# Conditioned gMLP, feed-forward and grouped attention stack with streamed split weights

A Trainium2 kernel in Tile, and a series of changes to it. Each change is traced through the code, then its result is given.

One list, `self.items`, holds the streamed weight blocks and every modulation row in the order of use; `load_to` brings them into `raw` slots by DMA ahead of need. `step` turns a modulation row into one column of a `self.modr` tile with a VectorE multiply and accumulate, and splits half a weight block into a high part `wh` (ScalarE) and a low part `wl` (VectorE). `get` keeps four such pairs ready for the TensorE loops `gemm_a` and `gemm_b`, which accumulate three products per block in PSUM. Each block's place in the list, and the rate in `RATES`, fix which columns are traced as written before `modulation` or `gate` reads them; data dependencies on the tiles order the engines. The residual stays in `self.x` through the gMLP, the two feed-forward layers and the attention with its masked softmax.

## The inputs

The reference program's inputs, by name, type and shape:

~~~text
x: float32 [1, 256, 2048]
c: float32 [1, 2048]
mod_w: float32 [2, 2, 2048, 6144]
mod_b: float32 [2, 2, 6144]
norm_g: float32 [2, 2, 2048]
mlp_w1: float32 [2, 2048, 8192]
mlp_w2: float32 [2, 8192, 2048]
a_w_in: float32 [1, 2048, 8192]
a_b_in: float32 [1, 8192]
a_ln_g: float32 [1, 4096]
a_ln_b: float32 [1, 4096]
a_w_s: float32 [1, 16, 128, 128]
a_b_s: float32 [1, 16, 128]
a_w_out: float32 [1, 4096, 2048]
a_b_out: float32 [1, 2048]
kv_norm_g: float32 [2048]
kv_mod_w: float32 [2048, 4096]
kv_mod_b: float32 [4096]
w_kv: float32 [2048, 3072]
cmp_pos_k: float32 [32, 128]
cmp_w1_k: float32 [4096, 256]
cmp_w2_k: float32 [256, 128]
cmp_pos_v: float32 [32, 128]
cmp_w1_v: float32 [4096, 256]
cmp_w2_v: float32 [256, 128]
b_w_qg: float32 [1, 2048, 2096]
b_w_o: float32 [1, 2048, 2048]
final_g: float32 [2048]
~~~

## The kernel

This version passes the check below. Parts that the changes do not touch are left out, as marked.

~~~python
from contextlib import ExitStack
import numpy as np
import concourse.bass as bass
import concourse.tile as tile
from concourse import mybir
from concourse.masks import make_identity
F32 = mybir.dt.float32
F32R = mybir.dt.float32r
AF = mybir.ActivationFunctionType
ALU = mybir.AluOpType
AX = mybir.AxisListType
PSUM = bass.MemoryType.PSUM
D = 2048
T = 256
KT = D // 128
FF = 8192
GW = 4096
NG = 4
HG = 4
HD = 128
NCMP = 15
VECS = (
# ... lines 23 to 26 left out
LOW, HIGH = range(4), range(4, 8)
V_ORDER = [(LOW, 0), (HIGH, 0), (HIGH, 1), (LOW, 1), (LOW, 2), (HIGH, 2), (HIGH, 3), (LOW, 3)]
N_VEC = sum(n for _, n in VECS)
EPS = 1e-6
NEG = -1.0e30
def run(gen):
    for _ in gen:
        pass
def chain(*gens):
    for gen in gens:
        yield from gen
def interleave(main, side, n_main, n_side):
    done = 0
    for i, _ in enumerate(main):
        want = (i + 1) * n_side // n_main
        while done < want:
            if next(side, StopIteration) is StopIteration:
                done = n_side
                break
            done += 1
    for _ in side:
        pass
class Kernel:
    def __init__(self, tc, A, out):
        self.tc, self.nc, self.A, self.out = tc, tc.nc, A, out
    LOOK = 4
    AHEAD = 3
    PACE = 2
    RATES = [(32, 49, 1.0), (49, 92, 0.81), (100, 113, 1.0), (113, 220, 0.78), (228, 248, 0.8), (248, 277, 0.55), (284, 300, 1.0)]
    def build_stream(self):
        A = self.A
        def g(w, n, kq):
            return ("g", A[w][n, kq])
        def mods(name, js):
            return [("m", A[name][j], name, j) for j in js]
        def quarter(kq):
            return [m for k in range(4 * kq, 4 * kq + 4) for m in mods("mod_00", (k, KT + k))]
        self.items = quarter(0)
        head = [g("a_w_in", 8 + s, kq) for slabs, kq in V_ORDER for s in slabs]
        soon = quarter(1) + quarter(2) + quarter(3)
        for i, o in enumerate(head):
            self.items += [o] + soon[i:i + 1]
        order = []
        def gemm(w, ns, kqs):
            order.extend(g(w, n, kq) for n in ns for kq in kqs)
        def raw(which):
            return [("r", A["cw1_" + which][b], which, b) for b in range(4)]
        def ffn(l):
            for c in range(4):
                gemm(f"w1_{l}", range(4 * c, 4 * c + 4), range(4))
                gemm(f"w2_{l}", range(4), range(4 * c, 4 * c + 4))
        for c in range(2):
            gemm("a_w_in", range(4 * c, 4 * c + 4), range(4))
            gemm("a_w_out", range(4), range(4 * c, 4 * c + 4))
        ffn(0)
        gemm("w_kv", (0, 1), range(4))
        for n, which in ((2, "k"), (3, "v")):
            for kq, r in enumerate(raw(which)):
                gemm("w_kv", (n,), (kq,))
                order.append(r)
        gemm("w_kv", (4, 5), range(4))
        gemm("w_q", range(4), range(4))
        gemm("w_o", range(4), (0, 1))
        gemm("w_o", range(4), (2, 3))
        ffn(1)
        rest = (
            mods("mod_00", range(32, 48))
            + mods("mod_01", range(48))
            + mods("mod_kv", range(32))
            + mods("mod_10", range(48))
            + mods("mod_11", range(48))
        )
        n_blocks, n_rest, want = len(head), 0, 0.0
        for o in order:
            self.items.append(o)
            if o[0] == "g":
                n_blocks += 1
                want += next((r for a, b, r in self.RATES if a <= n_blocks < b), 0.0)
                upto = min(len(rest), int(want))
                self.items += rest[n_rest:upto]
                n_rest = upto
        assert n_rest == len(rest), n_rest
        self.loaded = {}
        self.n_loaded = 0
        self.n_done = 0
    def more_loads(self, ctx, name):
        self.extra.append(ctx.enter_context(self.tc.tile_pool(name=name, bufs=self.LOOK)))
    def less_loads(self):
        self.extra.clear()
    def load_to(self, n):
        nc = self.nc
        while self.n_loaded < min(n, len(self.items)):
            i = self.n_loaded
            more = len(self.extra) > 0 and i % 2 == 0
            raw = self.extra[0].tile([128, 2048], F32, name="raw") if more else self.raw.tile([128, 2048], F32, name="raw")
            nc.sync.dma_start(out=raw, in_=self.items[i][1])
            self.loaded[i] = raw
            self.n_loaded += 1
    def step_stream(self):
        with ExitStack() as after:
            for ins in self.fence:
                after.enter_context(self.tc.issue_after(ins))
            return self.step()
    def step(self):
        nc = self.nc
        if self.half is None:
            i = self.n_done
            self.load_to(i + self.LOOK * (2 if self.extra else 1))
            item, raw = self.items[i], self.loaded.pop(i)
            self.n_done += 1
            if item[0] == "r":
                self.on_raw(item[2], item[3], raw)
                return "r"
            if item[0] == "m":
                _, _, name, j = item
                with ExitStack() as after:
                    for ins in self.splits[-self.PACE:][:1]:
                        after.enter_context(self.tc.issue_after(ins))
                    nc.vector.scalar_tensor_tensor(
                        out=raw, in0=raw, scalar=1.0, in1=self.cond, op0=ALU.mult, op1=ALU.mult,
                        accum_out=self.modr[name][:, j:j + 1],
                    )
                return "m"
            src, self.half = raw[:, 0:1024], raw[:, 1024:2048]
        else:
            src, self.half = self.half, None
        wh = self.wsp.tile([128, 2, 512], F32R, name="wh")
        wl = self.wsp.tile([128, 2, 512], F32R, name="wl")
        nc.scalar.copy(out=wh.rearrange("p k n -> p (k n)"), in_=src)
        self.splits.append(nc.vector.tensor_sub(
            out=wl.rearrange("p k n -> p (k n)"), in0=src, in1=wh.rearrange("p k n -> p (k n)").bitcast(F32)
        ).ins)
        self.ready.append((wh, wl))
        return "g"
    def get(self, ahead=AHEAD):
        while len(self.ready) <= ahead and (self.half is not None or self.n_done < len(self.items)):
            self.step_stream()
        return self.ready.pop(0)
    def gemm_b(self, hh, hl, n_kq, evac, drain=False):
        nc = self.nc
        ps = [self.acc.tile([128, 2, T], F32, name="acc") for _ in range(2)]
        def mm(wh, wl, f, k, kk):
            o = ps[f // 2][:, f % 2, :]
            fs = slice(f * 128, (f + 1) * 128)
            first = kk == 0 and f % 2 == 0
            last = kk == n_kq * 4 - 1
            nc.tensor.matmul(o, wh[:, k, fs], hh[kk], start=first, stop=False, skip_group_check=True)
            nc.tensor.matmul(o, wl[:, k, fs], hh[kk], start=False, stop=False, skip_group_check=True)
            nc.tensor.matmul(o, wh[:, k, fs], hl[kk], start=False, stop=last, skip_group_check=True)
        for half in range(2 * n_kq):
            self.norm_until(2 * half + 4)
# ... lines 178 to 184 left out
            else:
                for pair in range(2):
# ... lines 187 to 190 left out
                    yield
    def block_a(self, ps, hh, hl, half, start, stop):
        nc = self.nc
        wh, wl = self.get()
        for tb in range(2):
            ts_ = slice(tb * 128, (tb + 1) * 128)
            for k in range(2):
                kk = half * 2 + k
                nc.tensor.matmul(ps[tb], hh[kk][:, ts_], wh[:, k], start=start and k == 0, stop=False)
                nc.tensor.matmul(ps[tb], hh[kk][:, ts_], wl[:, k], start=False, stop=False)
                nc.tensor.matmul(ps[tb], hl[kk][:, ts_], wh[:, k], start=False, stop=stop and k == 1)
            yield tb
    def gemm_a(self, hh, hl, evac):
        ps = [self.acc.tile([128, 512], F32, name="acc") for _ in range(2)]
        for half in range(8):
            for tb in self.block_a(ps, hh, hl, half, half == 0, half == 7):
                if half == 7:
                    evac(tb, ps[tb])
                yield
    def square_sum(self, pair):
        nc = self.nc
        sq = self.tmp.tile([128, 2, T], F32, name="sq", tag="t2k")
        nc.scalar.activation(out=sq, in_=self.x[:, 2 * pair:2 * pair + 2, :], func=AF.Square)
        if pair == 0:
            nc.vector.tensor_add(out=self.ssq, in0=sq[:, 0], in1=sq[:, 1])
        else:
            nc.vector.tensor_add(out=self.ssq, in0=self.ssq, in1=sq[:, 0])
            return nc.vector.tensor_add(out=self.ssq, in0=self.ssq, in1=sq[:, 1]).ins
    def rms(self):
        nc = self.nc
        ms = self.aux.tile([128, 512], F32, name="aux")
        parts = [self.ssq] + self.tail
        self.tail = []
        for i, p in enumerate(parts):
            for tb in range(2):
                nc.tensor.matmul(
                    ms[:, tb:tb + 1], p[:, tb * 128:(tb + 1) * 128], self.mean[:, 0:1],
                    start=i == 0 and tb == 0, stop=i == len(parts) - 1, skip_group_check=True,
                )
        sd = self.tmp.tile([128, 2], F32, name="sd")
        nc.scalar.activation(out=sd, in_=ms[:, 0:2], func=AF.Sqrt, bias=self.eps)
        nc.vector.reciprocal(out=sd, in_=sd)
        rb = self.aux.tile([128, 512], F32, name="aux")
        for tb in range(2):
            nc.tensor.matmul(
                rb[:, tb * 128:(tb + 1) * 128], sd[:, tb:tb + 1].to_broadcast([128, 128]), self.ident, start=True, stop=True
            )
        return rb[:, 0:T]
    def normed(self, rb, g, s, hh, hl, ks=range(KT)):
        nc = self.nc
        for k in ks:
            h = self.hp.tile([128, T], F32R, name=f"hh{k}")
            l = self.hp.tile([128, T], F32R, name=f"hl{k}")
            t = self.tmp.tile([128, T], F32, name="ht", tag="t2k")
            nc.vector.scalar_tensor_tensor(
                out=t, in0=rb, scalar=g[:, k:k + 1], in1=self.x[:, k, :], op0=ALU.mult, op1=ALU.mult
            )
            hi = nc.scalar.activation(out=h, in_=t, func=AF.Identity, bias=s[:, k:k + 1]).ins
            lo = nc.vector.scalar_tensor_tensor(
                out=l, in0=t, scalar=s[:, k:k + 1], in1=h.bitcast(F32), op0=ALU.add, op1=ALU.subtract
            ).ins
            self.last_norm = (hi, lo)
            hh.append(h)
            hl.append(l)
    def modulation(self, name, g, k0=0, k1=KT):
        nc = self.nc
        m, b, gs = self.modr[name], self.modb[name], self.modg[name]
        for o in (0, KT):
            nc.vector.tensor_add(out=m[:, o + k0:o + k1], in0=m[:, o + k0:o + k1], in1=b[:, o + k0:o + k1])
        nc.vector.scalar_tensor_tensor(
            out=gs[:, k0:k1], in0=m[:, KT + k0:KT + k1], scalar=1.0, in1=g[:, k0:k1], op0=ALU.add, op1=ALU.mult
        )
        return gs, m[:, 0:KT]
    def gate(self, name):
        nc = self.nc
        m = self.modr[name]
        nc.vector.tensor_add(out=m[:, 32:48], in0=m[:, 32:48], in1=self.modb[name][:, 32:48])
        return m[:, 32:48]
    def add_gated(self, gate, n, pair, ps, last):
# ... lines 270 to 278 left out
        elif last:
            sq = self.tmp.tile([128, 2, T], F32, name="sq", tag="t2k")
# ... lines 281 to 284 left out
    def split(self, src, hi, lo):
        nc = self.nc
        nc.scalar.copy(out=hi, in_=src)
        nc.vector.tensor_sub(out=lo, in0=src, in1=hi.bitcast(F32))
    def slab_tiles(self):
        h = self.chp.tile([128, 4, T], F32R, name="ch")
        l = self.chp.tile([128, 4, T], F32R, name="cl")
        return h, l
    def chunk_out(self, slabs, gate, last):
        hh = [h[:, k, :] for h, _ in slabs for k in range(4)]
        hl = [l[:, k, :] for _, l in slabs for k in range(4)]
        for n in range(4):
            end = last and n == 3
            if end:
                self.tc.keep_in_program_order(self.nc.scalar.preload_act_table(AF.Sqrt))
            yield from self.gemm_b(
                hh, hl, len(slabs), lambda pair, ps, n=n: self.add_gated(gate, n, pair, ps, last), end
            )
    def run(self):
        with ExitStack() as ctx:
            self.body(ctx)
    def body(self, ctx):
        tc, nc, A = self.tc, self.nc, self.A
        pool = lambda name, bufs, **kw: ctx.enter_context(tc.tile_pool(name=name, bufs=bufs, **kw))
        self.const = pool("const", 1)
        self.raw = pool("raw", 4)
        self.wsp = pool("wsp", 4)
        self.hp = pool("hp", 1)
        self.tmp = pool("tmp", 4)
        self.acc = pool("acc", 4, space=PSUM)
        self.aux = pool("aux", 4, space=PSUM)
        const = self.const
        self.ready, self.tail, self.half, self.extra, self.splits = [], [], None, [], []
        self.n_normed, self.fence = KT, ()
        self.build_stream()
        self.ones = const.tile([128, 128], F32, name="ones")
        nc.vector.memset(self.ones, 1.0)
        self.eps = const.tile([128, 1], F32, name="eps")
        nc.vector.memset(self.eps, EPS)
        self.mean = const.tile([128, 1], F32, name="mean")
        nc.vector.memset(self.mean, 1.0 / D)
        self.cond = const.tile([128, D], F32, name="cond")
        self.x = const.tile([128, KT, T], F32, name="x")
        self.ssq = const.tile([128, T], F32, name="ssq")
        vecs = const.tile([128, N_VEC], F32, name="vecs")
        gctx, vctx = ExitStack(), ExitStack()
        vp = gctx.enter_context(tc.tile_pool(name="vp", bufs=1))
        vq = vctx.enter_context(tc.tile_pool(name="vq", bufs=1))
        c = self.raw.tile([128, 2048], F32, name="raw")[0:1, :]
        nc.sync.dma_start(out=c, in_=A["c"])
        bv = vq.tile([128, 1024], F32, name="bv")
        nc.sync.dma_start(out=bv[0:128:32], in_=A["b_v"])
        self.load_to(2)
        for q in range(4):
            nc.scalar.dma_start(out=self.x[:, 4 * q:4 * q + 4, :], in_=A["x"][:, 4 * q:4 * q + 4, :])
        nc.scalar.dma_start(out=vecs, in_=A["vecs"])
        nc.scalar.activation(out=c, in_=c, func=AF.Silu)
        for q in range(4):
            cp = self.acc.tile([128, 512], F32, name="acc")
            nc.tensor.matmul(cp, self.ones[0:1, :], c[:, q * 512:(q + 1) * 512], start=True, stop=True)
            nc.scalar.copy(out=self.cond[:, q * 512:(q + 1) * 512], in_=cp)
        self.tc.keep_in_program_order(nc.scalar.preload_act_table(AF.Sqrt))
        self.modb, self.modr, self.modg = {}, {}, {}
        at = 0
        v = {}
        for name, n in VECS:
            v[name] = vecs[:, at:at + n]
            at += n
        for name in ("mod_00", "mod_01", "mod_kv", "mod_10", "mod_11"):
            self.modb[name] = v["b" + name]
            self.modr[name] = const.tile([128, 48], F32, name="r" + name)
            self.modg[name] = const.tile([128, 16], F32, name="g" + name)
        self.ident = const.tile([128, 128], F32, name="ident")
        make_identity(nc, self.ident)
        for pair in range(8):
            self.fence = (self.square_sum(pair),)
        self.more_loads(vctx, "more")
        with gctx:
            self.gmlp(v, vp, bv, vctx)
        hh, hl = self.next_norm("mod_01", v["g_01"])
        with ExitStack() as fctx:
            self.ffn(fctx, 0, hh, hl, "mod_01")
        with ExitStack() as actx:
            self.attention(actx, v)
        hh, hl = self.next_norm("mod_11", v["g_11"])
        with ExitStack() as fctx:
            self.ffn(fctx, 1, hh, hl, "mod_11")
        rb = self.rms()
        for k in range(KT):
            nc.vector.scalar_tensor_tensor(
                out=self.x[:, k, :], in0=rb, scalar=v["g_fin"][:, k:k + 1], in1=self.x[:, k, :],
                op0=ALU.mult, op1=ALU.mult,
            )
            if k % 4 == 3:
                nc.sync.dma_start(out=self.out[:, k - 3:k + 1, :], in_=self.x[:, k - 3:k + 1, :])
    def next_norm(self, mod, g, keep=None):
        hh, hl = [], []
        g, s = self.modulation(mod, g)
        rb = self.rms()
        if keep is not None:
            self.nc.scalar.copy(out=keep, in_=rb)
        self.todo = iter([lambda k=k: self.normed(rb, g, s, hh, hl, (k,)) for k in range(KT)])
        self.n_normed = 0
        self.norm_until(2)
        self.fence = self.last_norm
        return hh, hl
    def norm_until(self, n):
        while self.n_normed < min(n, KT):
            next(self.todo)()
            self.n_normed += 1
    def ffn(self, ctx, l, hh, hl, mod):
        nc = self.nc
        gate = None
        self.chp = ctx.enter_context(self.tc.tile_pool(name=f"chp{l}", bufs=4))
        self.more_loads(ctx, f"more{l}")
        for c in range(4):
            if c == 3:
                self.less_loads()
            slabs = []
            for _ in range(4):
                ch, cl = self.slab_tiles()
                slabs.append((ch, cl))
                def relu2(pair, ps, ch=ch, cl=cl):
                    r = self.tmp.tile([128, 2, T], F32, name="r", tag="t2k")
                    f = slice(pair * 2, pair * 2 + 2)
                    nc.scalar.activation(out=r, in_=ps, func=AF.Relu)
                    nc.scalar.activation(out=r, in_=r, func=AF.Square)
                    self.split(r, ch[:, f, :], cl[:, f, :])
                run(self.gemm_b(hh, hl, 4, relu2))
            if gate is None:
                gate = self.gate(mod)
            run(self.chunk_out(slabs, gate, c == 3))
    def gmlp(self, vec, vp, bv, vctx):
        tc, nc, A = self.tc, self.nc, self.A
        b_u, ln_g, ln_b, b_out = vec["b_u"], vec["ln_g"], vec["ln_b"], vec["b_out"]
        with ExitStack() as ctx:
            v = vp.tile([128, 2, GW], F32, name="v")
            stats = vp.tile([128, 2, 8, 6], F32, name="stats")
            rbs = self.tmp.tile([128, T], F32, name="rbs", bufs=1)
            nc.scalar.copy(out=rbs, in_=self.rms())
            for _ in range(8):
                assert self.step_stream() == "m"
            self.fence = ()
            hh, hl = [], []
            def norm_quarter(q):
                g, s = self.modulation("mod_00", vec["g_00"], 4 * q, 4 * q + 4)
                self.normed(rbs, g, s, hh, hl, range(4 * q, 4 * q + 4))
            def cols(n):
                return slice(n * 512, (n + 1) * 512)
            def open_acc(n, first):
                ps = [
                    (self.acc if n % 4 < 2 else self.aux).tile([128, 512], F32, name="acc" if n % 4 < 2 else "aux")
                    for _ in range(2)
                ]
                if first:
                    p, c = n // 2 * 32, n % 2 * 512
                    for tb in range(2):
                        nc.tensor.matmul(ps[tb], self.ones[p:p + 1, :], bv[p:p + 1, c:c + 512], start=True, stop=False)
                return ps
            def close_acc(n, tb, ps, first, last):
                o = v[:, tb, cols(n)]
                if first:
                    nc.scalar.copy(out=o, in_=ps)
                else:
                    nc.vector.tensor_add(out=o, in0=ps, in1=o)
                if last:
                    nc.scalar.activation(out=o, in_=o, func=AF.Gelu_apprx_tanh)
                    nc.vector.bn_stats(out=stats[:, tb, n, :], in_=o)
            open_, fresh, normed, seen = {}, {}, 0, set()
            for at, (slabs, kq) in enumerate(V_ORDER):
# ... lines 455 to 460 left out
                for n in slabs:
# ... lines 462 to 468 left out
                    if keep:
                        open_[n] = ps
                        if opened:
                            fresh[n] = first
                    else:
                        for tb in range(2):
                            close_acc(n, tb, ps[tb], first if opened else fresh[n], kq == 3)
                    seen.add(n)
            vctx.close()
            vs = ctx.enter_context(tc.tile_pool(name="vs", bufs=2))
            self.chp = ctx.enter_context(tc.tile_pool(name="chp", bufs=4))
            mv = vp.tile([128, 2, 2], F32, name="mv")
            rs = vp.tile([128, 2], F32, name="rs")
            def layer_norm():
                for tb in range(2):
                    nc.vector.bn_aggr(out=mv[:, tb, :], in_=stats[:, tb, :, :])
                nc.scalar.activation(out=rs, in_=mv[:, :, 1], func=AF.Sqrt, bias=self.eps)
                nc.vector.reciprocal(out=rs, in_=rs)
                nc.vector.scalar_tensor_tensor(
                    out=mv[:, :, 0], in0=mv[:, :, 0], scalar=-1.0, in1=rs, op0=ALU.mult, op1=ALU.mult
                )
            def normalise(n):
                for tb in range(2):
                    o = v[:, tb, n * 512:(n + 1) * 512]
                    nc.scalar.activation(
                        out=o, in_=o, func=AF.Identity, scale=rs[:, tb:tb + 1], bias=mv[:, tb, 0:1]
                    )
            def mix_weights(g):
                w = vs.tile([128, 128], F32, name="ws")
                nc.scalar.dma_start(out=w, in_=A["w_s"][:, g, :])
                nc.gpsimd.affine_select(
                    out=w, in_=w, pattern=[[1, 128]], base=0, channel_multiplier=-1, compare_op=ALU.is_ge, fill=0.0
                )
                bs = vs.tile([128, 128], F32, name="bs")
                src = A["b_s"][g:g + 1, :]
                nc.scalar.dma_start(out=bs, in_=bass.AP(tensor=src.tensor, offset=src.offset, ap=[[0, 128], [1, 128]]))
                rp = self.aux.tile([128, 512], F32, name="aux")
                nc.tensor.matmul(rp[:, 0:128], self.ones, w, start=True, stop=True)
                return w, bs, rp
            gate = None
            gb = vp.tile([128, 16], F32, name="gb")
            for c in range(2):
                slabs = []
                for n in range(4 * c, 4 * c + 4):
                    ch, cl = self.slab_tiles()
                    slabs.append((ch, cl))
                    def mix(pair, ps, n=n, ch=ch, cl=cl):
                        g = n * 2 + pair
                        w, bs, rp = mix_weights(g)
                        u = self.tmp.tile([128, 2, T], F32, name="u", tag="t2k")
                        mp = self.aux.tile([128, 2, 2, 128], F32, name="aux")
                        for ff in range(2):
# ... lines 521 to 528 left out
                            t = vs.tile([128, 128], F32, name="t")
# ... lines 530 to 532 left out
                            m = vs.tile([128, 2, 128], F32, name="m")
# ... lines 534 to 547 left out
                if gate is None:
                    gate = self.gate("mod_00")
                    nc.vector.tensor_mul(out=gb, in0=gate, in1=b_out)
                    for k in range(KT):
                        nc.scalar.activation(
                            out=self.x[:, k, :], in_=self.x[:, k, :], func=AF.Identity, bias=gb[:, k:k + 1]
                        )
                run(self.chunk_out(slabs, gate, c == 1))
    def attention(self, ctx, vec):
        tc, nc, A = self.tc, self.nc, self.A
        ap = ctx.enter_context(tc.tile_pool(name="ap", bufs=1))
        tabs = {}
        for name in ("cos_k", "sin_k", "cos_q", "sin_q"):
            tabs[name] = ap.tile([128, T], F32, name=name)
            nc.scalar.dma_start(out=tabs[name], in_=A[name])
        kT = ap.tile([128, NG, 2, T], F32, name="kT")
        V = ap.tile([128, 2, 2, 512], F32, name="V")
        kcT = ap.tile([128, NG * NCMP], F32, name="kcT")
        vcT = ap.tile([128, NG, 128], F32, name="vcT")
        nc.gpsimd.memset(vcT, 0.0)
        gates = ap.tile([128, 2, 48], F32, name="gates")
        rbs = self.tmp.tile([128, T], F32, name="rbs", bufs=1)
        mask = ap.tile([128, 2, 128], F32, name="mask")
        mask01 = ap.tile([128, 2, NCMP], F32, name="mask01")
        maskc = ap.tile([128, 2, NCMP], F32, name="maskc")
        wgh = ap.tile([128, KT, 48], F32R, name="wgh")
        wgl = ap.tile([128, KT, 48], F32R, name="wgl")
        cmp_scope = ExitStack()
        cm = cmp_scope.enter_context(tc.tile_pool(name="cm", bufs=1))
        small = {}
# ... lines 578 to 580 left out
        ):
            small[name] = cm.tile(shape, F32, name=name)
            nc.scalar.dma_start(out=small[name], in_=A[name])
        nc.gpsimd.memset(mask, 0.0)
        nc.gpsimd.affine_select(
            out=mask[:, 1, :], in_=mask[:, 1, :], pattern=[[-1, 128]], base=0, channel_multiplier=1, compare_op=ALU.is_ge, fill=NEG
        )
        nc.gpsimd.memset(mask01, 1.0)
        nc.gpsimd.memset(maskc, 0.0)
        for m, fill in ((mask01, 0.0), (maskc, NEG)):
            nc.gpsimd.affine_select(
                out=m, in_=m, pattern=[[128, 2], [-16, NCMP]], base=-31, channel_multiplier=1,
                compare_op=ALU.is_ge, fill=fill,
            )
        hh, hl = self.next_norm("mod_kv", vec["g_kv"], rbs)
        def rope(ps, out, cos, sin):
            sw = self.tmp.tile([128, 2, T], F32, name="sw", tag="t2k")
            nc.scalar.copy(out=sw[0:64], in_=ps[64:128])
            nc.scalar.copy(out=sw[64:128], in_=ps[0:64])
            t = self.tmp.tile([128, 2, T], F32, name="rt", tag="t2k")
            nc.vector.tensor_mul(out=t, in0=ps, in1=cos[:, None, :].to_broadcast([128, 2, T]))
            nc.vector.tensor_mul(out=sw, in0=sw, in1=sin[:, None, :].to_broadcast([128, 2, T]))
            nc.vector.tensor_add(out=out, in0=t, in1=sw)
        kc = cm.tile([128, NG, T], F32, name="kc")
        vc = cm.tile([128, NG, T], F32, name="vc")
        hid, kps, hps = {}, {}, {}
        def blocks(which, src):
            kps[which] = kp = cm.tile([128, 32, NG, NCMP], F32, name="kp" + which)
            view = src.rearrange("d g (b p) -> d p g b", p=16)
            pos = small["pos_" + which]
            for h in range(2):
                for q in range(4):
                    p0 = h * 16 + q * 4
                    nc.vector.tensor_tensor(
                        out=kp[:, p0:p0 + 4], in0=view[:, q * 4:q * 4 + 4, :, h:h + NCMP],
                        in1=pos[:, p0:p0 + 4, None, None].to_broadcast([128, 4, NG, NCMP]), op=ALU.add,
                    )
        def cmp_layer1(which, b, raw):
            if b == 0:
                hps[which] = self.aux.tile([128, 2, 256], F32, name="aux")
# ... lines 621 to 629 left out
            if b == 3:
                hid[which] = cm.tile([128, 2, NG * NCMP], F32, name="hid" + which)
                nc.scalar.activation(out=hid[which], in_=hp[:, :, 0:NG * NCMP], func=AF.Gelu_apprx_tanh)
        def cmp_layer2():
            op = self.aux.tile([128, 512], F32, name="aux")
# ... lines 635 to 637 left out
            op = self.aux.tile([128, NG, 128], F32, name="aux")
# ... lines 639 to 647 left out
        kc = cm.tile([128, NG, T], F32, name="kc")
        vc = cm.tile([128, NG, T], F32, name="vc")
# ... lines 650 to 653 left out
        blocks("v", vc)
        def k_slab(br):
            return self.gemm_b(hh, hl, 4, lambda pair, ps: rope(
                ps, kT[:, 2 * pair:2 * pair + 2, br, :], tabs["cos_k"], tabs["sin_k"]))
        def v_slab(br):
            return self.gemm_a(hh, hl, lambda tb, ps: nc.scalar.copy(out=V[:, br, tb, :], in_=ps))
        run(k_slab(0))
# ... lines 661 to 671 left out
        a2 = ctx.enter_context(tc.tile_pool(name="a2", bufs=2))
        def gate_step():
            gp = self.aux.tile([128, 512], F32, name="aux")
# ... lines 675 to 680 left out
            gs = self.tmp.tile([128, T], F32, name="gs", tag="t2k")
            nc.scalar.copy(out=gs[0:48], in_=o)
            yield
            gt = self.aux.tile([128, 512], F32, name="aux")
# ... lines 685 to 695 left out
        def q_slab(g):
            qs[g] = a2.tile([128, HG, T], F32, name="q", bufs=3)
            yield from self.gemm_b(hh, hl, 4, lambda pair, ps: rope(
                ps, qs[g][:, 2 * pair:2 * pair + 2, :], tabs["cos_q"], tabs["sin_q"]))
        def attend(g):
            q = qs[g]
            if g < 2:
                oh = a2.tile([128, HG, T], F32R, name="oh")
                ol = a2.tile([128, HG, T], F32R, name="ol")
                os_[g] = [oh[:, h, :] for h in range(HG)], [ol[:, h, :] for h in range(HG)]
            else:
                os_[g] = tuple(
                    [self.hp.tile([128, T], F32R, name=f"{p}{(g - 2) * HG + h}") for h in range(HG)] for p in ("hh", "hl")
                )
            cp = self.aux.tile([128, 512], F32, name="aux")
            cs = cp[:, 0:2 * HG * 16].rearrange("p (t h n) -> p t h n", t=2, h=HG)[:, :, :, 0:NCMP]
            for h in range(HG):
                for tb in range(2):
                    nc.tensor.matmul(
                        cs[:, tb, h, :], q[:, h, tb * 128:(tb + 1) * 128], kcT[:, g * NCMP:(g + 1) * NCMP],
                        start=True, stop=True,
                    )
            yield
            pc = a2.tile([128, 2, HG, 32], F32, name="pc")
            nc.gpsimd.memset(pc, 0.0)
            e = a2.tile([128, 2 * HG, NCMP], F32, name="ce", bufs=1)
            st = a2.tile([128, 2 * HG, 2], F32, name="cst")
            for tb in range(2):
                nc.vector.tensor_tensor(
                    out=e[:, tb * HG:(tb + 1) * HG, :], in0=cs[:, tb],
                    in1=maskc[:, tb, None, :].to_broadcast([128, HG, NCMP]), op=ALU.add,
                )
            nc.vector.tensor_reduce(out=st[:, :, 0], in_=e, axis=AX.X, op=ALU.max)
            nc.vector.tensor_tensor(
                out=e, in0=e, in1=st[:, :, 0:1].to_broadcast([128, 2 * HG, NCMP]), op=ALU.subtract
            )
            nc.scalar.activation(out=e, in_=e, func=AF.Exp)
            for tb in range(2):
                nc.vector.tensor_tensor(
                    out=e[:, tb * HG:(tb + 1) * HG, :], in0=e[:, tb * HG:(tb + 1) * HG, :],
                    in1=mask01[:, tb, None, :].to_broadcast([128, HG, NCMP]), op=ALU.mult,
                )
            nc.vector.tensor_reduce(out=st[:, :, 0], in_=e, axis=AX.X, op=ALU.add)
            nc.vector.tensor_scalar(out=st[:, :, 0], in0=st[:, :, 0], scalar1=1e-30, scalar2=None, op0=ALU.max)
            nc.vector.reciprocal(out=st[:, :, 0], in_=st[:, :, 0])
# ... lines 741 to 749 left out
            ptp = self.aux.tile([128, 512], F32, name="aux")
            for tb in range(2):
                nc.tensor.transpose(
                    out=ptp[:, tb * 128:(tb + 1) * 128], in_=pc[:, tb].rearrange("p h n -> p (h n)"), identity=self.ident
                )
            pct = a2.tile([128, T], F32, name="pct", bufs=1)
            nc.scalar.copy(out=pct, in_=ptp[:, 0:T])
            yield
            P, op = {}, None
            def scores(h):
                sa = self.aux.tile([128, 2, T], F32, name="aux")
                sb = self.aux.tile([128, 2, T], F32, name="aux")
                nc.tensor.matmul(sb[:, :, 0:128], q[:, h, 0:128], kT[:, g, :, 0:128], start=True, stop=True)
                nc.tensor.matmul(sa, q[:, h, 128:256], kT[:, g, :, :], start=True, stop=True)
                st = a2.tile([128, 2, 2, 2], F32, name="st")
                p = a2.tile([128, 3, 2, 128], F32, name="p")
                P[h] = p, st
                for br in range(2):
                    for i, (o, m) in enumerate(((sb[:, br, 0:128], mask[:, 1, :]), (sa[:, br, :], mask.rearrange("p a b -> p (a b)")))):
                        nc.vector.tensor_tensor_reduce(
                            out=o, in0=o, in1=m, scale=-1.0, scalar=3.0e38, op0=ALU.add, op1=ALU.min,
                            accum_out=st[:, i, br, 0:1],
                        )
                for br in range(2):
                    nc.scalar.activation(
                        out=p[:, 0, br, :], in_=sb[:, br, 0:128], func=AF.Exp, scale=-1.0, bias=st[:, 0, br, 0:1],
                        accum_out=st[:, 0, br, 1:2],
                    )
                    nc.scalar.activation(
                        out=p[:, 1:3, br, :], in_=sa[:, br, :].rearrange("p (a b) -> p a b", a=2), func=AF.Exp,
                        scale=-1.0, bias=st[:, 1, br, 0:1], accum_out=st[:, 1, br, 1:2],
                    )
                nc.vector.tensor_scalar(out=st[:, :, :, 1], in0=st[:, :, :, 1], scalar1=1e-30, scalar2=None, op0=ALU.max)
                nc.vector.reciprocal(out=st[:, :, :, 1], in_=st[:, :, :, 1])
                nc.vector.tensor_mul(out=st[:, :, :, 1], in0=st[:, :, :, 1], in1=gv[:, :, g, h, 1:3])
                for br in range(2):
                    nc.scalar.mul(p[:, 0, br, :], p[:, 0, br, :], st[:, 0, br, 1:2])
                    nc.scalar.mul(p[:, 1:3, br, :], p[:, 1:3, br, :], st[:, 1, br, 1:2])
            def turn(h):
                p, _ = P.pop(h)
                ta = self.aux.tile([128, 2, 2, 128], F32, name="aux")
                tb_ = self.aux.tile([128, 2, T], F32, name="aux")
                for br in range(2):
                    nc.tensor.transpose(out=ta[:, br, 0, :], in_=p[:, 0, br, :], identity=self.ident)
                    nc.tensor.transpose(out=ta[:, br, 1, :], in_=p[:, 1, br, :], identity=self.ident)
                    nc.tensor.transpose(out=tb_[:, 0, br * 128:(br + 1) * 128], in_=p[:, 2, br, :], identity=self.ident)
                pa = a2.tile([128, 2, T], F32, name="pa")
                pb = a2.tile([128, 2, 128], F32, name="pb")
                nc.scalar.copy(out=pa.rearrange("p a b -> p (a b)"), in_=ta.rearrange("p a b c -> p (a b c)"))
                nc.vector.tensor_copy(out=pb.rearrange("p a b -> p (a b)"), in_=tb_[:, 0, :])
                return pa, pb
            def out(h, pa, pb, op):
                o = op[:, h % 2, :]
                for br in range(2):
                    nc.tensor.matmul(o, V[:, br, 0, g * 128:(g + 1) * 128], pa[:, br, :], start=br == 0, stop=False, skip_group_check=True)
                    nc.tensor.matmul(
                        o[:, 128:256], V[:, br, 1, g * 128:(g + 1) * 128], pb[:, br, :], start=False, stop=False,
                        skip_group_check=True,
                    )
                nc.tensor.matmul(
                    o, vcT[32 * h:32 * h + 32, g, :], pct[32 * h:32 * h + 32, :], start=False, stop=True,
                    skip_group_check=True,
                )
            scores(0)
            yield
            for h in range(HG):
# ... lines 816 to 820 left out
                if h % 2 == 0:
                    op = self.aux.tile([128, 2, T], F32, name="aux")
# ... lines 823 to 830 left out
        def o_chunk(groups, last):
            gate = self.gate("mod_10") if not last else self.modr["mod_10"][:, 32:48]
            hs = [t for g in groups for t in os_[g][0]]
            ls = [t for g in groups for t in os_[g][1]]
            for n in range(4):
                end = last and n == 3
                if end:
                    self.tc.keep_in_program_order(nc.scalar.preload_act_table(AF.Sqrt))
                yield from self.gemm_b(
                    hs, ls, 2, lambda pair, ps, n=n: self.add_gated(gate, n, pair, ps, last), end
                )
# ... lines 842 to 845 left out
def _blocks(w):
    k, n = w.shape
    return np.ascontiguousarray(w.reshape(k // 512, 4, 128, n // 512, 512).transpose(3, 0, 2, 1, 4)).reshape(
        n // 512, k // 512, 128, 2048
    )
def _mod_blocks(w):
    return np.ascontiguousarray(w.T).reshape(-1, 128, D)
def _vec(v):
    return np.ascontiguousarray(np.asarray(v).reshape(-1, 128).T)
def _rope_tables():
    half = HD // 2
    freqs = np.float32(10000.0) ** (-np.arange(half, dtype=np.float32) / np.float32(half))
    ang = np.arange(T, dtype=np.float32)[:, None] * freqs[None, :].astype(np.float32)
    cos, sin = np.cos(ang).T, np.sin(ang).T
    cos, sin = np.concatenate([cos, cos]), np.concatenate([-sin, sin])
    scale = np.float32(HD ** -0.5)
    return {"cos_k": cos, "sin_k": sin, "cos_q": cos * scale, "sin_q": sin * scale}
# ... lines 863 to 901 left out
def kernel(**inputs):
# ... lines 903 to 908 left out
    A = {
        n: nc.dram_tensor("in_" + n, v.shape, mybir.dt.from_np(v.dtype), kind="ExternalInput").ap()
        for n, v in arrays.items()
    }
    out = nc.dram_tensor("out_x", (128, KT, T), F32, kind="ExternalOutput").ap()
# ... lines 914 to 919 left out
~~~

## The check

Each version is built for the chip and then run in the instruction-level simulator with its race detector on. The run must end, and the outputs must be finite and agree with the reference within bounds. A version can fail by a data race (a PSUM bank conflict among them), a semaphore race, a deadlock, NaN or inf, wrong values, a read of memory that it has not written, or a refusal by the build. The simulator fills memory that was never written with NaN and refuses most reads of bytes that still belong to an earlier tile. Tile gives a tile its slot at its first write; tiles of one tag take their slots in the order in which the code first writes them, while other ready work may be reordered; a deadlock over slots is found when the kernel is built.

## Change 1, to the kernel above

~~~diff
--- before.py
+++ after.py
@@ -139,13 +139,10 @@
                 return "r"
             if item[0] == "m":
                 _, _, name, j = item
-                with ExitStack() as after:
-                    for ins in self.splits[-self.PACE:][:1]:
-                        after.enter_context(self.tc.issue_after(ins))
-                    nc.vector.scalar_tensor_tensor(
-                        out=raw, in0=raw, scalar=1.0, in1=self.cond, op0=ALU.mult, op1=ALU.mult,
-                        accum_out=self.modr[name][:, j:j + 1],
-                    )
+                nc.vector.scalar_tensor_tensor(
+                    out=raw, in0=raw, scalar=1.0, in1=self.cond, op0=ALU.mult, op1=ALU.mult,
+                    accum_out=self.modr[name][:, j:j + 1],
+                )
                 return "m"
             src, self.half = raw[:, 0:1024], raw[:, 1024:2048]
         else:
@@ -153,9 +150,9 @@
         wh = self.wsp.tile([128, 2, 512], F32R, name="wh")
         wl = self.wsp.tile([128, 2, 512], F32R, name="wl")
         nc.scalar.copy(out=wh.rearrange("p k n -> p (k n)"), in_=src)
-        self.splits.append(nc.vector.tensor_sub(
+        nc.vector.tensor_sub(
             out=wl.rearrange("p k n -> p (k n)"), in0=src, in1=wh.rearrange("p k n -> p (k n)").bitcast(F32)
-        ).ins)
+        )
         self.ready.append((wh, wl))
         return "g"
     def get(self, ahead=AHEAD):
~~~

The change drops the `issue_after` edge that held modulation multiplies behind an earlier `tensor_sub`, and stops recording those instructions in `self.splits`. Two things are to be checked: whether `raw`, `wh` and `wl` slots are still released without a cycle under any order the scheduler may choose, and whether every `accum_out` column of `self.modr` is still written before `modulation` or `gate` reads it.

The multiply writes `out=raw` in place and accumulates into a `self.modr` column in `const`, where each tile has a slot of its own, so it waits for no slot; its place relative to a `tensor_sub` only moves the moment a `raw` slot is freed. `load_to` reaches 4 items from item `i`, or 8 with `self.extra`, where even and odd items share two pools of 4. For its slot a load waits for users of lower items, of `c`, or of tiles in pools closed before it. `get` fills `self.ready` to 4 pairs against 4 `wsp` slots, so a fifth `wh` or `wl` waits for matmuls traced before it. Every wait points to a lower item or to earlier work, and no circle closes.

Each column read depends on the write traced before it, and `self.items` keeps its order. When the last half of block 48 is taken, the multiplies queued behind block 49 are traced: 16 + 0.81 gives the 16 columns of `gate("mod_00")`. `mod_01` has 50 against 48 at its norm and 64 against 64 at its gate. Before attention 147 cover the 144 through `mod_10`; `mod_11` has 179 against 176, then all 192.

Verdict: it passes the check.

Result: the version passed the check.

## Change 2, on top of change 1

~~~diff
--- before.py
+++ after.py
@@ -51,7 +51,6 @@
         self.tc, self.nc, self.A, self.out = tc, tc.nc, A, out
     LOOK = 4
     AHEAD = 3
-    PACE = 2
     RATES = [(32, 49, 1.0), (49, 92, 0.81), (100, 113, 1.0), (113, 220, 0.78), (228, 248, 0.8), (248, 277, 0.55), (284, 300, 1.0)]
     def build_stream(self):
         A = self.A
@@ -339,7 +338,7 @@
         for q in range(4):
             cp = self.acc.tile([128, 512], F32, name="acc")
             nc.tensor.matmul(cp, self.ones[0:1, :], c[:, q * 512:(q + 1) * 512], start=True, stop=True)
-            nc.scalar.copy(out=self.cond[:, q * 512:(q + 1) * 512], in_=cp)
+            nc.vector.tensor_copy(out=self.cond[:, q * 512:(q + 1) * 512], in_=cp)
         self.tc.keep_in_program_order(nc.scalar.preload_act_table(AF.Sqrt))
         self.modb, self.modr, self.modg = {}, {}, {}
         at = 0
@@ -354,7 +353,7 @@
         self.ident = const.tile([128, 128], F32, name="ident")
         make_identity(nc, self.ident)
         for pair in range(8):
-            self.fence = (self.square_sum(pair),)
+            self.square_sum(pair)
         self.more_loads(vctx, "more")
         with gctx:
             self.gmlp(v, vp, bv, vctx)
@@ -421,7 +420,6 @@
             nc.scalar.copy(out=rbs, in_=self.rms())
             for _ in range(8):
                 assert self.step_stream() == "m"
-            self.fence = ()
             hh, hl = [], []
             def norm_quarter(q):
                 g, s = self.modulation("mod_00", vec["g_00"], 4 * q, 4 * q + 4)
@@ -481,14 +479,11 @@
                     nc.vector.bn_aggr(out=mv[:, tb, :], in_=stats[:, tb, :, :])
                 nc.scalar.activation(out=rs, in_=mv[:, :, 1], func=AF.Sqrt, bias=self.eps)
                 nc.vector.reciprocal(out=rs, in_=rs)
-                nc.vector.scalar_tensor_tensor(
-                    out=mv[:, :, 0], in0=mv[:, :, 0], scalar=-1.0, in1=rs, op0=ALU.mult, op1=ALU.mult
-                )
             def normalise(n):
                 for tb in range(2):
                     o = v[:, tb, n * 512:(n + 1) * 512]
-                    nc.scalar.activation(
-                        out=o, in_=o, func=AF.Identity, scale=rs[:, tb:tb + 1], bias=mv[:, tb, 0:1]
+                    nc.vector.tensor_scalar(
+                        out=o, in0=o, scalar1=mv[:, tb, 0:1], scalar2=rs[:, tb:tb + 1], op0=ALU.subtract, op1=ALU.mult
                     )
             def mix_weights(g):
                 w = vs.tile([128, 128], F32, name="ws")
@@ -564,7 +559,7 @@
         nc.gpsimd.memset(vcT, 0.0)
         gates = ap.tile([128, 2, 48], F32, name="gates")
         rbs = self.tmp.tile([128, T], F32, name="rbs", bufs=1)
-        mask = ap.tile([128, 2, 128], F32, name="mask")
+        mask = ap.tile([128, 128], F32, name="mask")
         mask01 = ap.tile([128, 2, NCMP], F32, name="mask01")
         maskc = ap.tile([128, 2, NCMP], F32, name="maskc")
         wgh = ap.tile([128, KT, 48], F32R, name="wgh")
@@ -580,7 +575,7 @@
             nc.scalar.dma_start(out=small[name], in_=A[name])
         nc.gpsimd.memset(mask, 0.0)
         nc.gpsimd.affine_select(
-            out=mask[:, 1, :], in_=mask[:, 1, :], pattern=[[-1, 128]], base=0, channel_multiplier=1, compare_op=ALU.is_ge, fill=NEG
+            out=mask, in_=mask, pattern=[[-1, 128]], base=0, channel_multiplier=1, compare_op=ALU.is_ge, fill=NEG
         )
         nc.gpsimd.memset(mask01, 1.0)
         nc.gpsimd.memset(maskc, 0.0)
@@ -715,7 +710,7 @@
             yield
             pc = a2.tile([128, 2, HG, 32], F32, name="pc")
             nc.gpsimd.memset(pc, 0.0)
-            e = a2.tile([128, 2 * HG, NCMP], F32, name="ce", bufs=1)
+            e = a2.tile([128, 2 * HG, NCMP], F32, name="ce")
             st = a2.tile([128, 2 * HG, 2], F32, name="cst")
             for tb in range(2):
                 nc.vector.tensor_tensor(
@@ -761,27 +756,30 @@
                 st = a2.tile([128, 2, 2, 2], F32, name="st")
                 p = a2.tile([128, 3, 2, 128], F32, name="p")
                 P[h] = p, st
-                for br in range(2):
-                    for i, (o, m) in enumerate(((sb[:, br, 0:128], mask[:, 1, :]), (sa[:, br, :], mask.rearrange("p a b -> p (a b)")))):
-                        nc.vector.tensor_tensor_reduce(
-                            out=o, in0=o, in1=m, scale=-1.0, scalar=3.0e38, op0=ALU.add, op1=ALU.min,
-                            accum_out=st[:, i, br, 0:1],
-                        )
+                mb = mask[:, None, :].to_broadcast([128, 2, 128])
+                nc.vector.tensor_tensor(out=sb[:, :, 0:128], in0=sb[:, :, 0:128], in1=mb, op=ALU.add)
+                nc.vector.tensor_reduce(out=st[:, 0, :, 0], in_=sb[:, :, 0:128], axis=AX.X, op=ALU.max, negate=True)
+                nc.vector.tensor_tensor(out=sa[:, :, 128:256], in0=sa[:, :, 128:256], in1=mb, op=ALU.add)
+                nc.vector.tensor_reduce(out=st[:, 1, :, 0], in_=sa, axis=AX.X, op=ALU.max, negate=True)
                 for br in range(2):
                     nc.scalar.activation(
-                        out=p[:, 0, br, :], in_=sb[:, br, 0:128], func=AF.Exp, scale=-1.0, bias=st[:, 0, br, 0:1],
+                        out=p[:, 0, br, :], in_=sb[:, br, 0:128], func=AF.Exp, bias=st[:, 0, br, 0:1],
                         accum_out=st[:, 0, br, 1:2],
                     )
                     nc.scalar.activation(
                         out=p[:, 1:3, br, :], in_=sa[:, br, :].rearrange("p (a b) -> p a b", a=2), func=AF.Exp,
-                        scale=-1.0, bias=st[:, 1, br, 0:1], accum_out=st[:, 1, br, 1:2],
+                        bias=st[:, 1, br, 0:1], accum_out=st[:, 1, br, 1:2],
                     )
                 nc.vector.tensor_scalar(out=st[:, :, :, 1], in0=st[:, :, :, 1], scalar1=1e-30, scalar2=None, op0=ALU.max)
                 nc.vector.reciprocal(out=st[:, :, :, 1], in_=st[:, :, :, 1])
                 nc.vector.tensor_mul(out=st[:, :, :, 1], in0=st[:, :, :, 1], in1=gv[:, :, g, h, 1:3])
                 for br in range(2):
-                    nc.scalar.mul(p[:, 0, br, :], p[:, 0, br, :], st[:, 0, br, 1:2])
-                    nc.scalar.mul(p[:, 1:3, br, :], p[:, 1:3, br, :], st[:, 1, br, 1:2])
+                    nc.vector.tensor_scalar(
+                        out=p[:, 0, br, :], in0=p[:, 0, br, :], scalar1=st[:, 0, br, 1:2], scalar2=None, op0=ALU.mult
+                    )
+                    nc.vector.tensor_scalar(
+                        out=p[:, 1:3, br, :], in0=p[:, 1:3, br, :], scalar1=st[:, 1, br, 1:2], scalar2=None, op0=ALU.mult
+                    )
             def turn(h):
                 p, _ = P.pop(h)
                 ta = self.aux.tile([128, 2, 2, 128], F32, name="aux")
~~~

The change moves several copies and scalings to VectorE, drops the start-up fence, and rewrites the layer norm and the attention mask, maximum and exponential. Two things are to be checked: whether the scores in `sa` and `sb`, the bias in `st` and the `Exp` scale agree in sign, and whether `normalise` gets from `mv` and `rs` the operands its subtract and multiply need.

`op=ALU.add` leaves score plus `mask` in `sb[:, :, 0:128]` and `sa[:, :, 128:256]`; columns 0 to 127 of `sa` are earlier keys and need no mask. Both reductions take the maximum with `negate=True`, so `st` holds minus the maximum. Without a scale, `Exp` computes score plus mask minus maximum: no exponent exceeds 0, masked entries vanish, and the unmasked diagonal keeps each row's maximum an unmasked score.

`bn_aggr` leaves the mean in `mv[:, :, 0]` and the variance in `mv[:, :, 1]`; `rs` becomes 1/sqrt(variance + eps). With the product deleted, `mv[:, tb, 0:1]` is still the mean, so subtract then multiply gives (o − mean)·rs. Both scalars are F32, and the Trainium skill's page on DVE scalar operands asks that two pointer scalars share a dtype.

The fence held only ordering edges; the multiplies still depend on `self.cond` and their `raw` load. `mask` shrinks by 512 bytes per partition while the second `ce` slot adds 8 × 15 × 4 = 480, so the open pools need 32 bytes less.

Verdict: it passes the check.

Result: the version passed the check.

## Change 3, on top of change 2

~~~diff
--- before.py
+++ after.py
@@ -51,7 +51,7 @@
         self.tc, self.nc, self.A, self.out = tc, tc.nc, A, out
     LOOK = 4
     AHEAD = 3
-    RATES = [(32, 49, 1.0), (49, 92, 0.81), (100, 113, 1.0), (113, 220, 0.78), (228, 248, 0.8), (248, 277, 0.55), (284, 300, 1.0)]
+    RATES = [(32, 49, 1.0), (49, 92, 0.76), (100, 113, 1.0), (113, 220, 0.78), (228, 248, 0.8), (248, 277, 0.55), (284, 300, 1.0)]
     def build_stream(self):
         A = self.A
         def g(w, n, kq):
@@ -211,7 +211,7 @@
             nc.vector.tensor_add(out=self.ssq, in0=sq[:, 0], in1=sq[:, 1])
         else:
             nc.vector.tensor_add(out=self.ssq, in0=self.ssq, in1=sq[:, 0])
-            return nc.vector.tensor_add(out=self.ssq, in0=self.ssq, in1=sq[:, 1]).ins
+            nc.vector.tensor_add(out=self.ssq, in0=self.ssq, in1=sq[:, 1])
     def rms(self):
         nc = self.nc
         ms = self.aux.tile([128, 512], F32, name="aux")
@@ -310,7 +310,7 @@
         self.acc = pool("acc", 4, space=PSUM)
         self.aux = pool("aux", 4, space=PSUM)
         const = self.const
-        self.ready, self.tail, self.half, self.extra, self.splits = [], [], None, [], []
+        self.ready, self.tail, self.half, self.extra = [], [], None, []
         self.n_normed, self.fence = KT, ()
         self.build_stream()
         self.ones = const.tile([128, 128], F32, name="ones")
@@ -323,22 +323,18 @@
         self.x = const.tile([128, KT, T], F32, name="x")
         self.ssq = const.tile([128, T], F32, name="ssq")
         vecs = const.tile([128, N_VEC], F32, name="vecs")
-        gctx, vctx = ExitStack(), ExitStack()
-        vp = gctx.enter_context(tc.tile_pool(name="vp", bufs=1))
-        vq = vctx.enter_context(tc.tile_pool(name="vq", bufs=1))
-        c = self.raw.tile([128, 2048], F32, name="raw")[0:1, :]
-        nc.sync.dma_start(out=c, in_=A["c"])
-        bv = vq.tile([128, 1024], F32, name="bv")
-        nc.sync.dma_start(out=bv[0:128:32], in_=A["b_v"])
-        self.load_to(2)
-        for q in range(4):
-            nc.scalar.dma_start(out=self.x[:, 4 * q:4 * q + 4, :], in_=A["x"][:, 4 * q:4 * q + 4, :])
-        nc.scalar.dma_start(out=vecs, in_=A["vecs"])
-        nc.scalar.activation(out=c, in_=c, func=AF.Silu)
-        for q in range(4):
-            cp = self.acc.tile([128, 512], F32, name="acc")
-            nc.tensor.matmul(cp, self.ones[0:1, :], c[:, q * 512:(q + 1) * 512], start=True, stop=True)
-            nc.vector.tensor_copy(out=self.cond[:, q * 512:(q + 1) * 512], in_=cp)
+        with tc.tile_pool(name="first", bufs=1) as first:
+            c = first.tile([1, D], F32, name="c")
+            nc.sync.dma_start(out=c, in_=A["c"])
+            self.load_to(2)
+            for q in range(4):
+                nc.scalar.dma_start(out=self.x[:, 4 * q:4 * q + 4, :], in_=A["x"][:, 4 * q:4 * q + 4, :])
+            nc.scalar.dma_start(out=vecs, in_=A["vecs"])
+            nc.scalar.activation(out=c, in_=c, func=AF.Silu)
+            for q in range(4):
+                cp = self.acc.tile([128, 512], F32, name="acc")
+                nc.tensor.matmul(cp, self.ones[0:1, :], c[:, q * 512:(q + 1) * 512], start=True, stop=True)
+                nc.vector.tensor_copy(out=self.cond[:, q * 512:(q + 1) * 512], in_=cp)
         self.tc.keep_in_program_order(nc.scalar.preload_act_table(AF.Sqrt))
         self.modb, self.modr, self.modg = {}, {}, {}
         at = 0
@@ -353,10 +349,9 @@
         self.ident = const.tile([128, 128], F32, name="ident")
         make_identity(nc, self.ident)
         for pair in range(8):
+            assert self.step_stream() == "m"
             self.square_sum(pair)
-        self.more_loads(vctx, "more")
-        with gctx:
-            self.gmlp(v, vp, bv, vctx)
+        self.gmlp(v)
         hh, hl = self.next_norm("mod_01", v["g_01"])
         with ExitStack() as fctx:
             self.ffn(fctx, 0, hh, hl, "mod_01")
@@ -410,22 +405,26 @@
             if gate is None:
                 gate = self.gate(mod)
             run(self.chunk_out(slabs, gate, c == 3))
-    def gmlp(self, vec, vp, bv, vctx):
+    def gmlp(self, vec):
         tc, nc, A = self.tc, self.nc, self.A
         b_u, ln_g, ln_b, b_out = vec["b_u"], vec["ln_g"], vec["ln_b"], vec["b_out"]
         with ExitStack() as ctx:
+            vp = ctx.enter_context(tc.tile_pool(name="vp", bufs=1))
+            vctx = ExitStack()
+            vq = vctx.enter_context(tc.tile_pool(name="vq", bufs=1))
+            self.more_loads(vctx, "more")
             v = vp.tile([128, 2, GW], F32, name="v")
             stats = vp.tile([128, 2, 8, 6], F32, name="stats")
             rbs = self.tmp.tile([128, T], F32, name="rbs", bufs=1)
             nc.scalar.copy(out=rbs, in_=self.rms())
-            for _ in range(8):
-                assert self.step_stream() == "m"
             hh, hl = [], []
             def norm_quarter(q):
                 g, s = self.modulation("mod_00", vec["g_00"], 4 * q, 4 * q + 4)
                 self.normed(rbs, g, s, hh, hl, range(4 * q, 4 * q + 4))
             def cols(n):
                 return slice(n * 512, (n + 1) * 512)
+            bv = vq.tile([128, 1024], F32, name="bv")
+            nc.scalar.dma_start(out=bv[0:128:32], in_=A["b_v"])
             def open_acc(n, first):
                 ps = [
                     (self.acc if n % 4 < 2 else self.aux).tile([128, 512], F32, name="acc" if n % 4 < 2 else "aux")
~~~

The change lowers one rate in `RATES`, gives `c` its own pool, moves the `vp`, `vq` and `more` pools into `gmlp`, and steps the first eight stream items beside `square_sum`. Two things are to be checked: whether the stream has written every column of `modr` that each `gate` and `modulation` reads by then, and whether the moved pools open and close in nested order.

`rest` queues 16 columns of `mod_00`, then 48 of `mod_01`. Blocks 33 to 48 earn 16, and blocks 49 to 91 now earn 43 × 0.76 = 32.68: 48.68 in all. With `ahead` at `AHEAD`, `get` fills 4 pairs before it pops, so taking the last half of block n finishes the multiplies queued behind block n + 1. At `next_norm("mod_01")`, after block 96, 48 are traced, and columns 0 to 31 need 16 + 32 = 48.

In `ffn`, `gate = self.gate(mod)` follows the four `gemm_b` of chunk 0, blocks 97 to 112. Blocks 100 to 112 add 13 and block 113 adds 0.78: 62.46, so 62 are traced, 46 of them for `mod_01`. `gate` reads `m[:, 32:48]`, and nothing has written columns 46 and 47. `mod_11` falls short too, 191 of 192 at its gate, but the second `ffn` comes later.

`first` closes with its `with`. `vp` enters `ctx`; `vq` and `more` enter `vctx`, which closes before `vs` and `chp` open, so the pools nest. The gate still reads unwritten memory.

Verdict: it reads memory that it has not written, or goes out of bounds.

Result: the version read memory that it had not written, or went out of bounds.

~~~text
RuntimeError: Attempt to read data for sbuf tensor rmod_01_117 (id: 18) accessed memory that's partially uninitialized
~~~

## Change 4, to the kernel above

~~~diff
--- before.py
+++ after.py
@@ -424,7 +424,6 @@
             nc.scalar.copy(out=rbs, in_=self.rms())
             for _ in range(8):
                 assert self.step_stream() == "m"
-            self.fence = ()
             hh, hl = [], []
             def norm_quarter(q):
                 g, s = self.modulation("mod_00", vec["g_00"], 4 * q, 4 * q + 4)
@@ -777,14 +776,18 @@
                     )
                     nc.scalar.activation(
                         out=p[:, 1:3, br, :], in_=sa[:, br, :].rearrange("p (a b) -> p a b", a=2), func=AF.Exp,
-                        scale=-1.0, bias=st[:, 1, br, 0:1], accum_out=st[:, 1, br, 1:2],
+                        bias=st[:, 1, br, 0:1], accum_out=st[:, 1, br, 1:2],
                     )
                 nc.vector.tensor_scalar(out=st[:, :, :, 1], in0=st[:, :, :, 1], scalar1=1e-30, scalar2=None, op0=ALU.max)
                 nc.vector.reciprocal(out=st[:, :, :, 1], in_=st[:, :, :, 1])
                 nc.vector.tensor_mul(out=st[:, :, :, 1], in0=st[:, :, :, 1], in1=gv[:, :, g, h, 1:3])
                 for br in range(2):
-                    nc.scalar.mul(p[:, 0, br, :], p[:, 0, br, :], st[:, 0, br, 1:2])
-                    nc.scalar.mul(p[:, 1:3, br, :], p[:, 1:3, br, :], st[:, 1, br, 1:2])
+                    nc.vector.tensor_scalar(
+                        out=p[:, 0, br, :], in0=p[:, 0, br, :], scalar1=st[:, 0, br, 1:2], scalar2=None, op0=ALU.mult
+                    )
+                    nc.vector.tensor_scalar(
+                        out=p[:, 1:3, br, :], in0=p[:, 1:3, br, :], scalar1=st[:, 1, br, 1:2], scalar2=None, op0=ALU.mult
+                    )
             def turn(h):
                 p, _ = P.pop(h)
                 ta = self.aux.tile([128, 2, 2, 128], F32, name="aux")
~~~

The change leaves `self.fence` set after the first eight stream steps, removes `scale=-1.0` from the `Exp` over `sa`, and moves the scaling of `p` to VectorE. Two things are to be checked: whether the `Exp` over `sa` has the sign that `tensor_tensor_reduce` leaves in `sa` and `st`, and whether the edges from the retained fence form no cycle with later stream steps.

`tensor_tensor_reduce` adds score and mask, multiplies by `scale=-1.0` and keeps the minimum. `sa` therefore holds −(score + mask), and `st[:, 1, br, 0:1]` holds minus the row's maximum. An ACTIVATE computes func(scale·in + bias), as the Trainium skill's page on ScalarE activation LUTs states. The `Exp` over `sb` still has `scale=-1.0` and gives exp(score + mask − max). The `Exp` over `sa` now has scale 1: a masked entry, where `NEG` is −1.0e30, enters as +1.0e30 and overflows to infinity. In columns 128 to 255 of `sa`, 128 × 127 / 2 = 8,128 entries per branch are masked. The sums of rows 0 to 126 in `accum_out` become infinite, their reciprocals 0, and the moved scaling forms infinity times 0, which is NaN.

After the loop over `pair`, `self.fence` holds the last `tensor_add` of `square_sum`. That add waits on `self.x` and `tmp` slots, and every stream step is traced after it, so the retained edges run forward only and close no circle. The first `Exp` over `sa` already breaks the check.

Verdict: it produces NaN or inf.

Result: the version produced NaN or inf.

~~~text
NonfiniteError: dt.float32@aux_16543_set:[[512, 128], [1, 256]]_acted has 8149 nonfinite elements, 24.8687744140625%
~~~

## Change 5, on top of change 2

~~~diff
--- before.py
+++ after.py
@@ -211,7 +211,7 @@
             nc.vector.tensor_add(out=self.ssq, in0=sq[:, 0], in1=sq[:, 1])
         else:
             nc.vector.tensor_add(out=self.ssq, in0=self.ssq, in1=sq[:, 0])
-            return nc.vector.tensor_add(out=self.ssq, in0=self.ssq, in1=sq[:, 1]).ins
+            nc.vector.tensor_add(out=self.ssq, in0=self.ssq, in1=sq[:, 1])
     def rms(self):
         nc = self.nc
         ms = self.aux.tile([128, 512], F32, name="aux")
@@ -310,7 +310,7 @@
         self.acc = pool("acc", 4, space=PSUM)
         self.aux = pool("aux", 4, space=PSUM)
         const = self.const
-        self.ready, self.tail, self.half, self.extra, self.splits = [], [], None, [], []
+        self.ready, self.tail, self.half, self.extra = [], [], None, []
         self.n_normed, self.fence = KT, ()
         self.build_stream()
         self.ones = const.tile([128, 128], F32, name="ones")
@@ -768,18 +768,14 @@
                     )
                     nc.scalar.activation(
                         out=p[:, 1:3, br, :], in_=sa[:, br, :].rearrange("p (a b) -> p a b", a=2), func=AF.Exp,
-                        bias=st[:, 1, br, 0:1], accum_out=st[:, 1, br, 1:2],
+                        scale=-1.0, bias=st[:, 1, br, 0:1], accum_out=st[:, 1, br, 1:2],
                     )
                 nc.vector.tensor_scalar(out=st[:, :, :, 1], in0=st[:, :, :, 1], scalar1=1e-30, scalar2=None, op0=ALU.max)
                 nc.vector.reciprocal(out=st[:, :, :, 1], in_=st[:, :, :, 1])
                 nc.vector.tensor_mul(out=st[:, :, :, 1], in0=st[:, :, :, 1], in1=gv[:, :, g, h, 1:3])
                 for br in range(2):
-                    nc.vector.tensor_scalar(
-                        out=p[:, 0, br, :], in0=p[:, 0, br, :], scalar1=st[:, 0, br, 1:2], scalar2=None, op0=ALU.mult
-                    )
-                    nc.vector.tensor_scalar(
-                        out=p[:, 1:3, br, :], in0=p[:, 1:3, br, :], scalar1=st[:, 1, br, 1:2], scalar2=None, op0=ALU.mult
-                    )
+                    nc.scalar.mul(p[:, 0, br, :], p[:, 0, br, :], st[:, 0, br, 1:2])
+                    nc.scalar.mul(p[:, 1:3, br, :], p[:, 1:3, br, :], st[:, 1, br, 1:2])
             def turn(h):
                 p, _ = P.pop(h)
                 ta = self.aux.tile([128, 2, 2, 128], F32, name="aux")
~~~

The change puts `scale=-1.0` on the `Exp` over `sa`, returns the scaling of `p` to ScalarE, and deletes `self.splits` and the return value of `square_sum`. Two things are to be checked: whether the `Exp` over `sa` matches the sign of the masked scores and of the bias in `st`, and whether nothing still reads `self.splits` or the value `square_sum` returned.

In the version it starts from, `tensor_tensor` adds `mb` to `sa[:, :, 128:256]` with no negation, so `sa` holds score + mask. The reduction over `sa` with `negate=True` puts minus the maximum in `st[:, 1, :, 0]`. With `scale=-1.0` the `Exp` over `sa` computes exp(−(score + mask) − max). `mask` is `NEG`, −1.0e30, wherever the column exceeds the row, so such an entry enters as +1.0e30 and gives infinity. That is 128 × 127 / 2 = 8,128 of the 128 × 256 entries of each branch. Rows 0 to 126 all hold at least one, their sums in `accum_out` are infinite, and the reciprocal 0 times infinity is NaN. The `Exp` over `sb` has no scale and stays right, so the two halves of the softmax disagree in sign.

`step` no longer reads or appends to `self.splits`, and `body` calls `self.square_sum(pair)` without keeping a value; `self.fence` starts as `()`. Those deletions are harmless. The scaling by `nc.scalar.mul` multiplies by the same `st` columns, but it receives values that are already infinite.

Verdict: it produces NaN or inf.

Result: the version produced NaN or inf.

~~~text
NonfiniteError: dt.float32@aux_16542_set:[[512, 128], [1, 256]]_acted has 8149 nonfinite elements, 24.8687744140625%
~~~

## Change 6, on top of change 2

~~~diff
--- before.py
+++ after.py
@@ -51,7 +51,7 @@
         self.tc, self.nc, self.A, self.out = tc, tc.nc, A, out
     LOOK = 4
     AHEAD = 3
-    RATES = [(32, 49, 1.0), (49, 92, 0.81), (100, 113, 1.0), (113, 220, 0.78), (228, 248, 0.8), (248, 277, 0.55), (284, 300, 1.0)]
+    RATES = [(28, 92, 0.82), (100, 113, 1.0), (113, 220, 0.78), (228, 248, 0.8), (248, 277, 0.55), (284, 300, 1.0)]
     def build_stream(self):
         A = self.A
         def g(w, n, kq):
@@ -211,7 +211,7 @@
             nc.vector.tensor_add(out=self.ssq, in0=sq[:, 0], in1=sq[:, 1])
         else:
             nc.vector.tensor_add(out=self.ssq, in0=self.ssq, in1=sq[:, 0])
-            return nc.vector.tensor_add(out=self.ssq, in0=self.ssq, in1=sq[:, 1]).ins
+            nc.vector.tensor_add(out=self.ssq, in0=self.ssq, in1=sq[:, 1])
     def rms(self):
         nc = self.nc
         ms = self.aux.tile([128, 512], F32, name="aux")
@@ -310,7 +310,7 @@
         self.acc = pool("acc", 4, space=PSUM)
         self.aux = pool("aux", 4, space=PSUM)
         const = self.const
-        self.ready, self.tail, self.half, self.extra, self.splits = [], [], None, [], []
+        self.ready, self.tail, self.half, self.extra = [], [], None, []
         self.n_normed, self.fence = KT, ()
         self.build_stream()
         self.ones = const.tile([128, 128], F32, name="ones")
@@ -323,22 +323,18 @@
         self.x = const.tile([128, KT, T], F32, name="x")
         self.ssq = const.tile([128, T], F32, name="ssq")
         vecs = const.tile([128, N_VEC], F32, name="vecs")
-        gctx, vctx = ExitStack(), ExitStack()
-        vp = gctx.enter_context(tc.tile_pool(name="vp", bufs=1))
-        vq = vctx.enter_context(tc.tile_pool(name="vq", bufs=1))
-        c = self.raw.tile([128, 2048], F32, name="raw")[0:1, :]
-        nc.sync.dma_start(out=c, in_=A["c"])
-        bv = vq.tile([128, 1024], F32, name="bv")
-        nc.sync.dma_start(out=bv[0:128:32], in_=A["b_v"])
-        self.load_to(2)
-        for q in range(4):
-            nc.scalar.dma_start(out=self.x[:, 4 * q:4 * q + 4, :], in_=A["x"][:, 4 * q:4 * q + 4, :])
-        nc.scalar.dma_start(out=vecs, in_=A["vecs"])
-        nc.scalar.activation(out=c, in_=c, func=AF.Silu)
-        for q in range(4):
-            cp = self.acc.tile([128, 512], F32, name="acc")
-            nc.tensor.matmul(cp, self.ones[0:1, :], c[:, q * 512:(q + 1) * 512], start=True, stop=True)
-            nc.vector.tensor_copy(out=self.cond[:, q * 512:(q + 1) * 512], in_=cp)
+        with tc.tile_pool(name="first", bufs=1) as first:
+            c = first.tile([1, D], F32, name="c")
+            nc.sync.dma_start(out=c, in_=A["c"])
+            self.load_to(2)
+            for q in range(4):
+                nc.scalar.dma_start(out=self.x[:, 4 * q:4 * q + 4, :], in_=A["x"][:, 4 * q:4 * q + 4, :])
+            nc.scalar.dma_start(out=vecs, in_=A["vecs"])
+            nc.scalar.activation(out=c, in_=c, func=AF.Silu)
+            for q in range(4):
+                cp = self.acc.tile([128, 512], F32, name="acc")
+                nc.tensor.matmul(cp, self.ones[0:1, :], c[:, q * 512:(q + 1) * 512], start=True, stop=True)
+                nc.vector.tensor_copy(out=self.cond[:, q * 512:(q + 1) * 512], in_=cp)
         self.tc.keep_in_program_order(nc.scalar.preload_act_table(AF.Sqrt))
         self.modb, self.modr, self.modg = {}, {}, {}
         at = 0
@@ -353,10 +349,9 @@
         self.ident = const.tile([128, 128], F32, name="ident")
         make_identity(nc, self.ident)
         for pair in range(8):
+            assert self.step_stream() == "m"
             self.square_sum(pair)
-        self.more_loads(vctx, "more")
-        with gctx:
-            self.gmlp(v, vp, bv, vctx)
+        self.gmlp(v)
         hh, hl = self.next_norm("mod_01", v["g_01"])
         with ExitStack() as fctx:
             self.ffn(fctx, 0, hh, hl, "mod_01")
@@ -410,22 +405,26 @@
             if gate is None:
                 gate = self.gate(mod)
             run(self.chunk_out(slabs, gate, c == 3))
-    def gmlp(self, vec, vp, bv, vctx):
+    def gmlp(self, vec):
         tc, nc, A = self.tc, self.nc, self.A
         b_u, ln_g, ln_b, b_out = vec["b_u"], vec["ln_g"], vec["ln_b"], vec["b_out"]
         with ExitStack() as ctx:
+            vp = ctx.enter_context(tc.tile_pool(name="vp", bufs=1))
+            vctx = ExitStack()
+            vq = vctx.enter_context(tc.tile_pool(name="vq", bufs=1))
+            self.more_loads(vctx, "more")
             v = vp.tile([128, 2, GW], F32, name="v")
             stats = vp.tile([128, 2, 8, 6], F32, name="stats")
             rbs = self.tmp.tile([128, T], F32, name="rbs", bufs=1)
             nc.scalar.copy(out=rbs, in_=self.rms())
-            for _ in range(8):
-                assert self.step_stream() == "m"
             hh, hl = [], []
             def norm_quarter(q):
                 g, s = self.modulation("mod_00", vec["g_00"], 4 * q, 4 * q + 4)
                 self.normed(rbs, g, s, hh, hl, range(4 * q, 4 * q + 4))
             def cols(n):
                 return slice(n * 512, (n + 1) * 512)
+            bv = vq.tile([128, 1024], F32, name="bv")
+            nc.scalar.dma_start(out=bv[0:128:32], in_=A["b_v"])
             def open_acc(n, first):
                 ps = [
                     (self.acc if n % 4 < 2 else self.aux).tile([128, 512], F32, name="acc" if n % 4 < 2 else "aux")
~~~

The change merges the first two `RATES` entries into one at 0.82, gives `c` its own pool, moves the `vp`, `vq` and `more` pools into `gmlp`, and starts the stream beside `square_sum`. Two things are to be checked: whether columns 32 to 47 of each `modr` tile are written before `gate` reads them, and whether the moved pools open and close in nested order.

Columns 32 to 47 of `mod_00` are the first 16 entries of `rest`. `n_blocks` starts at 32 and is raised before the rate is looked up, so the range from 28 earns nothing before block 33. Blocks 33 to 48 are the `a_w_in` slabs of chunk 0, and `gate = self.gate("mod_00")` stands between them and the `a_w_out` blocks. `get` fills 4 pairs and `wsp` holds 4, so when the last half of block 48 is taken the stream has reached the first half of block 50. It has traced the multiplies queued behind block 49: 17 × 0.82 = 13.94, so 13. `gate` reads `m[:, 32:48]`, but only columns 32 to 44 have a write before it; 45, 46 and 47 are not yet written.

`mod_01` falls short too: 48.38 + 13 + 0.78 gives 62 of 64 at its gate. `ffn` follows `gmlp`, so `mod_00` is met first.

`vp` enters `ctx`, `vq` and `more` enter `vctx`, and `vctx.close()` precedes `vs` and `chp`; `first` ends with its `with`. The pools nest, and the unwritten columns decide.

Verdict: it reads memory that it has not written, or goes out of bounds.

Result: the version read memory that it had not written, or went out of bounds.

~~~text
RuntimeError: Attempt to read data for sbuf tensor rmod_00_115 (id: 16) accessed memory that's partially uninitialized
~~~
